# A change to a kernel

A Trainium2 kernel in raw Bass. Each change is traced through the code before it is run; then its result is given, and at the end why.

## The inputs

From the reference program:

~~~python
D_MODEL = 1024
BATCH = 1
SEQ = 512
DEPTH = 2
CHUNK = 64
HEAD_DIM = 64
CONV_WIDTH = 4
ROPE_THETA = 10000.0
EPS = 1e-6
N_BRANCH = 4
LRU_WIDTH = D_MODEL
LRU_BLOCKS = D_MODEL // HEAD_DIM
LRU_BLOCK = LRU_WIDTH // LRU_BLOCKS
LRU_C = 8.0
SSD_WIDTH = D_MODEL
SSD_HEAD_DIM = 64
SSD_HEADS = SSD_WIDTH // SSD_HEAD_DIM
SSD_GROUPS = 2
SSD_STATE = 128
SSD_CONV_CH = SSD_WIDTH + 2 * SSD_GROUPS * SSD_STATE
SWA_HEADS = D_MODEL // HEAD_DIM
SWA_KV_HEADS = 4
SWA_WIDTH = SWA_HEADS * HEAD_DIM
SWA_KV_WIDTH = SWA_KV_HEADS * HEAD_DIM
WINDOW = 128
WINDOW_CHUNKS = WINDOW // CHUNK
DIFF_HEADS = D_MODEL // (2 * HEAD_DIM)
DIFF_WIDTH = DIFF_HEADS * 2 * HEAD_DIM
Q_BLOCK = 128
IN_SIZES = (LRU_WIDTH, LRU_WIDTH,
            SSD_WIDTH, SSD_CONV_CH, SSD_HEADS,
            SWA_WIDTH, SWA_KV_WIDTH, SWA_KV_WIDTH, SWA_WIDTH,
            DIFF_WIDTH, DIFF_WIDTH, DIFF_WIDTH, DIFF_WIDTH,
            N_BRANCH * D_MODEL)
D_IN = sum(IN_SIZES)
~~~

The reference program's inputs, by name, type and shape:

~~~text
x: float32 [1, 512, 1024]
pre_norm_g: float32 [2, 1024]
w_in: float32 [2, 1024, 15376]
b_merge: float32 [2, 4096]
lru_conv_w: float32 [2, 4, 1024]
lru_conv_b: float32 [2, 1024]
lru_w_r: float32 [2, 16, 64, 64]
lru_b_r: float32 [2, 1024]
lru_w_i: float32 [2, 16, 64, 64]
lru_b_i: float32 [2, 1024]
lru_lambda: float32 [2, 1024]
ssd_conv_w: float32 [2, 4, 1536]
ssd_conv_b: float32 [2, 1536]
ssd_dt_bias: float32 [2, 16]
ssd_a_log: float32 [2, 16]
ssd_d: float32 [2, 16]
ssd_norm_g: float32 [2, 1024]
swa_sinks: float32 [2, 16]
diff_lq1: float32 [2, 64]
diff_lk1: float32 [2, 64]
diff_lq2: float32 [2, 64]
diff_lk2: float32 [2, 64]
diff_norm_g: float32 [2, 128]
w_branch: float32 [2, 4, 1024, 1024]
w_out: float32 [2, 1024, 1024]
post_norm_g: float32 [2, 1024]
~~~

## The kernel

This version passes the check below. Parts that the changes do not touch are left out, as marked.

~~~python
import math
from contextlib import ExitStack
import numpy as np
import concourse.bass as bass
from concourse import mybir
F32 = mybir.dt.float32
F16 = mybir.dt.float16
BF16 = mybir.dt.bfloat16
ACT = mybir.ActivationFunctionType
ALU = mybir.AluOpType
AX = mybir.AxisListType.X
P = 128
D = 1024
S = 512
L = 2
KT = D // P
ST = S // P
# ... lines 18 to 31 left out
PANELS = []
# ... lines 33 to 54 left out
SLOT = {(k, i): p for p, (k, i, _, _) in enumerate(PANELS)}
OUT0 = SLOT[("out", 0)]
LOADS = []
for _p in range(OUT0):
    LOADS += [_p] + ([OUT0 + _p - (OUT0 - 7)] if OUT0 - 7 <= _p < OUT0 - 3 else [])
LOAD_OF = {p: n for n, p in enumerate(LOADS)}
VECTOR_FREES = {"xa", "conv", "ga", "z", "gc", "gd", "br", "out"}
ROTATED = ("kc", "qc", "qd", "kd")
SSD_SLOT = [16, 17, 18, 19, 21, 22, 23, 24]
# ... lines 64 to 66 left out
DIFF0 = SLOT[("qd", 0)] + 5
DIFF_END = {DIFF0 + 4 * h + 4: h for h in range(4)}
CONV_SLOTS = [p for p in range(NP) if PANELS[p][0] in ("xa", "conv")]
GATES_AT = 2
# ... lines 71 to 79 stand in the diff
    "act_free": 68, "cols_in": 32, "conv_first": 20, "conv_silu": 12, "conv_tanh": 12, "cs_done": 1, "cs_ready": 1,
    "dec_ready": 1, "df_T": 32, "df_Tr": 32, "df_a": 32, "df_e": 32, "df_m": 32, "df_n": 4, "df_nT": 8, "df_o": 32,
    "df_or": 32, "df_s": 32, "df_sq": 4, "df_y": 8, "dt_raw": 1, "cs_rows": 1, "rows_out": 16, "seg_in0": 64, "seg_in1": 64, "dta_ready": 1, "dve_free": 92,
    "fin_ss": 4, "fin_sum": 4, "first_cols": 2, "first_hi": 2, "first_in": 16, "first_lo": 2, "first_par": 3,
    "first_turned": 1, "gate_ready": 32, "h_hi": 16, "h_lo": 16, "hi_done": 79, "lam_e": 2, "lo_done": 79,
    "load0": 624, "lru_a2": 8, "lru_beta": 4, "lru_bw": 8, "lru_gates": 8, "lru_par": 1, "lru_v": 8, "lru_vv": 8,
# ... lines 86 to 92 stand in the diff
}
ENTERED_BY_PARTS = {"xn_T", "h_hi", "h_lo"}
def at(name, n, layer):
    return (layer - (name in ENTERED_BY_PARTS)) * PER_LAYER[name] + n
def product_steps(p):
# ... lines 98 to 102 left out
        return 8, 9
    if p in SSD_SLOT:
# ... lines 105 to 111 stand in the diff
    return PANELS[tile // 2][0] in VECTOR_FREES
def act_frees(tile):
# ... lines 114 to 119 left out
    return sum(PANELS[t // 2][0] in ("ga", "z", "gc", "gd", "mg") for t in range(tile))
# ... lines 121 to 124 left out
    return sum(PANELS[t // 2][0] in ("ga", "z", "gc", "gd") for t in range(tile + 1))
def conv_tiles(p):
    return 2 * sum(q < p for q in CONV_SLOTS)
K_ID, K_TRI, K_ONES, K_COS, K_SIN = 0, 128, 256, 384, 896
K_KEPT = 1408
K_ML, K_MR, K_N = 1408, 1536, 1792
A_G, A_BM, A_CW, A_CB, A_BR, A_BI, A_LAM, A_N = 0, 8, 40, 72, 80, 88, 96, 104
B_CW, B_CB, B_NG, B_DG, B_N = 0, 48, 60, 68, 69
R_DTB, R_AL, R_D, R_SINK, R_LQ, R_LI, R_N = 0, 16, 32, 48, 64, 320, 322
def program(nc, x, w_in, w_branch, w_out, w_r, w_i, cols_a, cols_b, rows, post_g, consts, out):
    ctx = ExitStack()
    with ctx:
# ... lines 137 to 140 left out
        M = sb("M", [P, 8, S])
        ys = sb("ys", [P, 2, 4096])
        X = sb("X", [P, 11264])
        Y = sb("Y", [P, 8416])
# ... lines 145 to 148 left out
        K = sb("K", [P, K_KEPT])
# ... lines 150 to 154 left out
        small = sb("small", [P, 141])
        taps = sb("taps", [P, 80])
        sums = nc.dram_tensor("sums", (L, HD, P), F32, kind="Internal").ap()
        PS = ctx.enter_context(nc.psum_tensor("PS", [P, 8, 512], F32))
        ident, tri, ones = (K[:, a:a + P] for a in (K_ID, K_TRI, K_ONES))
# ... lines 160 to 194 left out
        wbd = Y[:, 3072:5120].rearrange("p (t r n) -> p t r n", t=8, r=2)
        dtw = Y[:, 2048:2176].rearrange("p (k n) -> p k n", k=KT)
        dtws = Y[:, 2176:2304].bitcast(F16).rearrange("p (h k n) -> p h k n", h=2, k=KT)
        seg = [Y[:, 3072:4096].rearrange("p (j l) -> p j l", j=8), M[:, 6:8, :].rearrange("p u (j l) -> p (u j) l", j=4)]
# ... lines 199 to 205 stand in the diff
        csT = Y[0:HD, 7680:7808]
        dE = Y[:, 0:2048].rearrange("p (e t n) -> p e t n", e=2, t=2)
        dA = Y[:, 2048:3072].rearrange("p (e n) -> p e n", e=2)
        dPT = Y[:, 3072:4096].rearrange("p (e n) -> p e n", e=2)
# ... lines 210 to 213 left out
        Mseq = M[:, :, :].rearrange("p a b -> p (a b)").rearrange("p (s n) -> p s n", s=ST)
# ... lines 215 to 225 left out
        eps = small[:, 68:69]
# ... lines 227 to 237 left out
        names = ["cols_in", "first_in", "step_in", "second_in", "rows_in", "first_turned", "first_cols", "first_hi",
                 "first_lo", "first_par", "xn_ready", "stored", "wbd_zero", "wbd_in", "post_in", "load0", "load1",
                 "hi_done", "lo_done", "tile_done", "act_free", "dve_free", "gate_ready", "act_chain", "dve_chain",
                 "pool_chain", "xn_T", "h_hi", "h_lo", "dt_raw", "sp_in", "sp_exp", "dta_ready", "cs_done",
# ... lines 242 to 252 stand in the diff
        x_in = [s["x_in0"], s["x_in1"], s["x_in2"], s["x_in3"]]
        early, late = slice(0, 3 * P), slice(3 * P, S)
        def split_part(p, h):
            if p < OUT0:
# ... lines 257 to 267 left out
        def load_columns(sp, of_layer):
            sp.dma_start(rowsA, cols_a[of_layer:of_layer + 1].rearrange("a r p -> (a r) p")).then_inc(s["cols_in"], 16)
            sp.dma_start(rowsB, cols_b[of_layer:of_layer + 1].rearrange("a r p -> (a r) p")).then_inc(s["cols_in"], 16)
# ... lines 271 to 285 left out
        def whole_at(k):
            return PS[:, (4, 5, 6, 7, 2, 3, 4, 5)[k]]
# ... lines 288 to 291 left out
        def start_columns(act, layer):
            act.wait_ge(s["first_turned"], at("first_turned", 1, layer))
            act.activation(colA[:, :], PS[:, 4, 0:A_N], ACT.Copy).then_inc(s["first_cols"], 1)
            act.activation(colB[:, :], PS[:, 5, 0:B_N], ACT.Copy).then_inc(s["first_cols"], 1)
# ... lines 296 to 325 left out
        def turned_lo(dve, layer, last):
            for k in range(KT):
                dve.wait_ge(s["h_hi"], at("h_hi", KT * last + k + 1, layer))
                tokens = late if last else early
                dve.scalar_tensor_tensor(out=hT[:, 1, k, tokens], in0=turned_at(k, last), scalar=colA[:, A_G + k:A_G + k + 1],
                                         in1=hT[:, 0, k, tokens], op0=ALU.mult, op1=ALU.subtract).then_inc(s["h_lo"], 1)
        block_guard = nc.Block()
# ... lines 333 to 342 stand in the diff
            load_rows(sp, 0)
            sp.dma_start(Y[:, 0:K_N - K_KEPT], consts[:, K_KEPT:K_N]).then_inc(s["masks_in"], 16)
            sp.dma_start(K[:, K_COS:K_KEPT], consts[:, K_COS:K_KEPT]).then_inc(s["tables_in"], 16)
# ... lines 346 to 411 left out
        def _(pe):
            pe.wait_ge(s["consts_in"], 16)
            start_tensor(pe, 0)
            def one_layer(layer, nxt):
# ... lines 416 to 559 left out
                def between(p):
                    if p == 0:
                        pe.wait_ge(s["first_lo"], at("first_lo", 2, layer))
                        for q in range(ST):
                            for k in range(KT):
                                o = PS[:, 4, 16 * q:16 * q + 16]
                                mm(o, hT[:, 0, k, q * P:q * P + P], dtws[:, 0, k, :], k == 0, False)
                                mm(o, hT[:, 0, k, q * P:q * P + P], dtws[:, 1, k, :], False, False)
# ... lines 568 to 575 stand in the diff
                        mm(PS[:, 6, 0:64], ones, d, True, True)
                        mm(PS[0:HD, 7, 0:P], d, tri, True, True).then_inc(s["cs_done"], 1)
                    if p in SSD_SLOT:
                        q = SSD_SLOT.index(p)
                        g, c = divmod(q, 4)
                        pe.wait_ge(s["ssd_mt"], at("ssd_mt", q + 1, layer))
                        pe.wait_ge(s["ssd_x"], at("ssd_x", q + 1, layer))
                        for j in range(8):
                            mm(PS[:, 4, HD * j:HD * j + HD], est[:, j, :], xdt[:, j, :], True, True)
                        if c > 0:
                            pe.wait_ge(s["ssd_st"], at("ssd_st", 3 * g + c, layer))
# ... lines 587 to 611 left out
                def gates(p):
                    if p > 0 and PANELS[p - 1][0] == "ga":
                        for u in range(2):
                            t = 2 * PANELS[p - 1][1] + u
                            if t == 0:
# ... lines 617 to 625 stand in the diff
                            pe.wait_ge(s["dve_free"], at("dve_free", dve_frees(2 * SLOT[("xa", t // 2)] + u), layer))
                            mm(PS[:, 4 + 2 * u, :], wbd[:, t, 0, :], cbuf[:, u, :], True, True)
                            mm(PS[:, 5 + 2 * u, :], wbd[:, t, 1, :], cbuf[:, u, :], True, True).then_inc(s["lru_gates"], 1)
                def middle(p):
                    if p in TURN_OF:
                        i = TURN_OF[p]
                        for u in range(2):
# ... lines 633 to 639 stand in the diff
                                pe.wait_ge(s["ssd_st"], at("ssd_st", SSD_SLOT.index(p) + 1, layer))
                            src = BT[:, u, :] if i == 8 else wbuf[:, u, :]
                            for q in range(ST):
                                last = pe.transpose(PS[:, 5 + 2 * u, q * P:q * P + P], src[:, q * P:q * P + P], ident)
                            last.then_inc(s["xt_done"], 1)
                    if p in SSD_END:
                        g = SSD_END[p]
                        pe.wait_ge(s["ssd_norm"], at("ssd_norm", g + 1, layer))
                        pe.wait_ge(s["ssd_y"], at("ssd_y", 4 * g + 4, layer))
# ... lines 649 to 670 left out
                def turn(of, k):
                    if k == 0:
                        pe.wait_ge(s["xn_ready"], at("xn_ready", 3, of))
                        pe.wait_ge(s["first_cols"], at("first_cols", 2, of))
# ... lines 675 to 679 left out
                def turn_last(k):
                    if k == 0:
                        pe.wait_ge(s["xn_ready"], at("xn_ready", 4, layer))
# ... lines 683 to 701 stand in the diff
                        for u in range(2):
                            mm(PS[:, u], weight(0, k, u), hT[:, 0, k, :], k == 0, False)
                    for k in range(6, KT):
                        turn_whole(k)
# ... lines 706 to 758 left out
        def _(act):
            def square_x(q):
# ... lines 761 to 764 left out
                act.activation(nss[:, q:q + 1], nss[:, q:q + 1], ACT.Sqrt, scale=1.0 / D, bias=eps).then_inc(s["first_ss"], 1)
# ... lines 766 to 773 stand in the diff
            act.activation(wsp[:, 0, 0], stage[:, 0], ACT.Copy, scale=WS).then_inc(s["first_hi"], 1)
            for k in range(KT):
                act.wait_ge(s["whole_T"], k + 1)
                act.activation(hT[:, 0, k, :], whole_at(k), ACT.Copy, scale=colA[:, A_G + k:A_G + k + 1]).then_inc(s["whole_hi"], 1)
            act.wait_ge(s["step_in"], at("step_in", 16, 0))
            act.activation(dtws[:, 0], dtw, ACT.Copy, scale=WS).then_inc(s["first_hi"], 1)
            second_scalar(act, 0)
            chain = [0]
            def one_layer(layer, nxt):
                def link(ins):
                    chain[0] += 1
                    ins.then_inc(s["act_chain"], 1)
                    act.wait_ge(s["act_chain"], chain[0])
                def split_hi(n):
                    p = LOADS[n]
                    if n >= NS:
                        act.wait_ge(load[n % NS], at("load0", 16 * (n // NS), layer))
                    if NB <= p < OUT0:
                        act.wait_ge(s["tile_done"], at("tile_done", 2 * (p - NB + 1), layer))
                    act.activation(split_part(p, 0), stage[:, n % NS], ACT.Copy, scale=WS).then_inc(s["hi_done"], 1)
                def copy(o, i, scale=1.0):
                    return act.activation(o, i, ACT.Copy, scale=scale)
                def evacuate(p, u):
                    kind, i, _, _ = PANELS[p]
                    tile = 2 * p + u
                    bank = PS[:, tile % 4]
                    act.wait_ge(s["tile_done"], at("tile_done", tile + 1, layer))
                    if kind in ("ga", "z", "gc", "gd", "mg"):
                        n = gate_writes(tile)
                        if n >= 2:
                            act.wait_ge(s["dve_free"], at("dve_free", dve_frees(gate_user(n - 2)), layer))
                        if kind == "mg":
                            bm = halfA[:, A_BM + 2 * i + u:A_BM + 2 * i + u + 1]
                            act.activation(G[:, u], bank, ACT.Tanh, scale=0.5 * IWS, bias=bm).then_inc(s["act_free"], 1)
                        else:
                            act.activation(G[:, u], bank, ACT.Tanh, scale=0.5 * IWS).then_inc(s["gate_ready"], 1)
                    elif kind in ("xa", "conv"):
                        n = conv_tiles(p) + u
                        if 2 <= n < 10:
                            act.wait_ge(s["lru_ww"], at("lru_ww", n - 1, layer))
                        if n >= 10:
                            act.wait_ge(s["conv_silu"], at("conv_silu", n - 8 - 1, layer))
                        if kind == "xa":
                            t = 2 * i + u
                            tap, bias = tapsA[:, 24 + t:25 + t], colA[:, A_CB + t:A_CB + t + 1]
                        else:
                            t = i + u
                            tap, bias = tapsB[:, 36 + t:37 + t], colB[:, B_CB + t:B_CB + t + 1]
                        if p == 0:
                            act.wait_ge(s["first_par"], at("first_par", 3, layer))
                        act.activation(cbuf[:, u, :], bank, ACT.Identity, scale=tap, bias=bias).then_inc(s["conv_first"], 1)
                    elif kind in ROTATED:
                        n = rope_index(p)
                        if n >= 1:
                            act.wait_ge(s["rope_done"], at("rope_done", n, layer))
                        if kind == "qd" and i == 0:
                            act.wait_ge(s["y_lo"], at("y_lo", 24, layer))
                        copy(rraw[:, u, :], bank, IWS if kind in ("kc", "kd") else IWS / 8).then_inc(s["act_free"], 1)
                    elif kind in ("vc", "vd"):
                        if kind == "vd" and i >= 2:
                            act.wait_ge(s["df_o"], at("df_o", 8 * (i - 1), layer))
                        dst = vC if kind == "vc" else vD[i % 2]
                        copy(dst[:, 2 * u:2 * u + 2, :].rearrange("p c n -> p (c n)"), bank, IWS).then_inc(s["act_free"], 1)
                    elif kind == "out":
                        square = 3072 + S * (2 * i + u)
                        act.activation(Y[:, square:square + S], bank, ACT.Square, accum_out=part[:, i, u:u + 1]).then_inc(s["out_sq"], 1)
                def square(g, c):
                    act.wait_ge(s["ssd_y"], at("ssd_y", 4 * g + c + 1, layer))
                    link(act.activation(squares, z[g][:, c, :], ACT.Square, accum_out=gss[:, c:c + 1]))
# ... lines 843 to 852 stand in the diff
                def exponentials(p):
# ... lines 854 to 870 left out
                def before(p):
# ... lines 872 to 891 left out
                    if p > 0 and PANELS[p - 1][0] == "conv":
                        for u in range(2):
# ... lines 894 to 897 left out
                            act.activation(rbuf[:, u, :], cbuf[:, u, :], ACT.Tanh, scale=0.5).then_inc(s["conv_tanh"], 1)
                    if SWA0 <= p < SWA0 + 8:
                        for e in range(2):
                            n = 2 * (p - SWA0) + e
                            act.wait_ge(s["sw_m"], at("sw_m", n + 1, layer))
                            for g in range(4):
                                act.activation(sE[:, e, g, :], PS[:, 4 + 2 * e, P * g:P * g + P],
                                               ACT.Exp, bias=sm[:, e, g:g + 1], accum_out=ssum[:, e, g:g + 1])
                            act.activation(sd[:, e], sd[:, e], ACT.Exp).then_inc(s["sw_e"], 1)
                    if p in DIFF_END:
# ... lines 908 to 913 stand in the diff
                        act.wait_ge(s["lru_vv"], at("lru_vv", 2 * j + 2, layer))
                        act.activation(vbuf, vbuf, ACT.Sqrt).then_inc(s["lru_beta"], 1)
                    if p == 0:
                        act.wait_ge(s["sp_in"], at("sp_in", 1, layer))
                        link(act.activation(ea, rowp[:, R_AL:R_AL + 16], ACT.Exp))
                        act.activation(spw[:, 2, :], spw[:, 1, :], ACT.Exp).then_inc(s["sp_exp"], 1)
# ... lines 920 to 922 left out
                    if p == MIXES_IN:
                        act.wait_ge(s["lam_e"], at("lam_e", 1, layer))
                        act.activation(lsum, lsum, ACT.Exp).then_inc(s["lam_e"], 1)
# ... lines 926 to 940 left out
                def middle(p):
# ... lines 942 to 959 left out
                    if p in SSD_END:
                        g = SSD_END[p]
                        for t in range(4):
# ... lines 963 to 972 stand in the diff
                            n = 2 * (p - DIFF0) + e
                            act.wait_ge(s["df_o"], at("df_o", n + 1, layer))
                            copy(dO[:, n % 8, :], PS[:, 5 + 2 * e, 0:P])
                            if n >= 2:
# ... lines 977 to 982 stand in the diff
                    if kind == "qc" and i >= 2:
                        act.wait_ge(s["sw_s"], at("sw_s", 4 * (i - 1), layer))
                    if kind in ("qd", "kd") and i >= 2:
                        act.wait_ge(s["df_s"], at("df_s", 8 * (i - 1), layer))
                    if kind == "qc" and i == 0:
                        act.wait_ge(s["ssd_out"], at("ssd_out", 8, layer))
                    act.wait_ge(s["rope_done"], at("rope_done", rope_index(p - 1) + 1, layer))
                    for t in range(2):
                        copy(dst[HD * t:HD * t + HD, t], by_chunks(kind, rcos[HD * t:HD * t + HD])).then_inc(s["rope_hi"], 1)
                def after(p):
                    if SWA0 < p <= SWA0 + 8:
                        for e in range(2):
                            n = 2 * (p - 1 - SWA0) + e
                            j, i = divmod(n, 4)
                            act.wait_ge(s["sw_y"], at("sw_y", n + 1, layer))
                            if n == 0:
                                act.wait_ge(s["tile_done"], at("tile_done", 2 * (SLOT[("br", 3)] + 1), layer))
                            copy(Y_HI[0][:, 2 * j:2 * j + 2, i * P:i * P + P], sy[:, e]).then_inc(s["y_hi"], 1)
                    if PANELS[p][0] == "br" and PANELS[p][1] >= 12:
                        i = PANELS[p][1] - 12
                        for u in range(2):
                            act.wait_ge(s["m_acc"], at("m_acc", 16 + 2 * i + u + 1, layer))
                            if i == 0 and u == 0:
                                act.wait_ge(s["tile_done"], at("tile_done", 2 * (SLOT[("br", 11)] + 1), layer))
                            copy(Y_HI[0][:, 2 * i + u, :], M[:, 2 * i + u, :], 1.0 / P).then_inc(s["m_hi"], 1)
                for p in range(NP):
# ... lines 1009 to 1023 stand in the diff
                        act.wait_ge(s["fin_sum"], at("fin_sum", q + 1, layer))
                        act.activation(ss[:, q:q + 1], ss[:, q:q + 1], ACT.Sqrt, scale=1.0 / D, bias=eps64).then_inc(s["fin_ss"], 1)
                        if nxt:
                            act.wait_ge(s["x_new"], at("x_new", q + 1, layer))
                            link(act.activation(ys[:, 1, D * q:D * q + D], xres[:, q, :], ACT.Square, accum_out=nss[:, q:q + 1]))
                            act.activation(nss[:, q:q + 1], nss[:, q:q + 1], ACT.Sqrt, scale=1.0 / D, bias=eps).then_inc(s["pre_ss"], 1)
# ... lines 1030 to 1039 left out
        def _(dve):
# ... lines 1041 to 1044 left out
                dve.tensor_scalar(Mseq[:, q, :], xres[:, q, :], nrin[:, q:q + 1], None, ALU.mult).then_inc(s["xn_ready"], 1)
# ... lines 1046 to 1063 left out
            def one_layer(layer, nxt):
                def link(ins):
                    chain[0] += 1
                    ins.then_inc(s["dve_chain"], 1)
                    dve.wait_ge(s["dve_chain"], chain[0])
                def stt(o, a, c, b, op0, op1):
                    return dve.scalar_tensor_tensor(out=o, in0=a, scalar=c, in1=b, op0=op0, op1=op1)
                def tt(o, a, b, op):
                    return dve.tensor_tensor(o, a, b, op)
                def split_lo(n):
                    p = LOADS[n]
                    dve.wait_ge(s["hi_done"], at("hi_done", n, layer))
                    stt(split_part(p, 1), stage[:, n % NS], WS, split_part(p, 0), ALU.mult, ALU.subtract).then_inc(s["lo_done"], 1)
# ... lines 1077 to 1081 left out
                def evacuate(p, u):
                    kind, i, _, _ = PANELS[p]
                    tile = 2 * p + u
                    bank = PS[:, tile % 4]
                    if kind in ("ga", "z", "gc", "gd"):
                        dve.wait_ge(s["gate_ready"], at("gate_ready", gate_uses(tile), layer))
                        if kind == "ga":
                            dst, g, b = gbuf[:, u, :], G[:, u], bank
                        elif kind == "z":
                            dst = z[i // 2][:, 2 * u:2 * u + 2, PW * (i % 2):PW * (i % 2) + PW]
                            g, b = G[:, u].rearrange("p (c n) -> p c n", c=2), bank.rearrange("p (c n) -> p c n", c=2)
                        else:
                            if kind == "gc" and i >= 2 and u == 0:
                                dve.wait_ge(s["sw_y"], at("sw_y", 4 * (i - 1), layer))
                            dst, g, b = (gC if kind == "gc" else gD)[i % 2][:, u, :], G[:, u], bank
                        stt(dst, g, 1.0, b, ALU.add, ALU.mult).then_inc(s["dve_free"], 1)
                    elif kind in ("xa", "conv"):
                        dve.wait_ge(s["conv_first"], at("conv_first", conv_tiles(p) + u + 1, layer))
                        if kind == "xa":
                            convolve(u, bank, tapsA, 2 * i + u, 8)
                        else:
                            convolve(u, bank, tapsB, i + u, 12)
                        dve.wait_ge(s["dve_free"], at("dve_free", dve_frees(tile), layer))
                    elif kind == "br":
                        dve.wait_ge(s["act_free"], at("act_free", act_frees(tile - 2), layer))
                        dve.wait_ge(s["tile_done"], at("tile_done", tile + 1, layer))
                        if i < 4:
                            dst = M[:, 2 * i + u, :]
                        else:
                            n = 2 * (i - 4) + u
                            if n >= 2:
                                dve.wait_ge(s["m_acc"], at("m_acc", n - 1, layer))
                            dst = T[:, S * u:S * u + S]
                        stt(dst, G[:, u], 1.0, bank, ALU.add, ALU.mult).then_inc(s["dve_free"], 1)
                    if u == 1 and kind in ROTATED:
                        dve.wait_ge(s["act_free"], at("act_free", act_frees(2 * p + 1), layer))
                        n = rope_index(p)
                        if n == 0:
                            dve.wait_ge(s["tables_in"], 16)
                        if n >= 1:
                            dve.wait_ge(s["rope_hi"], at("rope_hi", 2 * n, layer))
                            dve.wait_ge(s["rope_lo"], at("rope_lo", 2 * n, layer))
                        link(tt(rcos, rraw, cosT.unsqueeze(1).to_broadcast([P, 2, S]), ALU.mult))
# ... lines 1125 to 1160 left out
                def decays(p):
                    if p in SSD_SLOT:
                        q = SSD_SLOT.index(p)
# ... lines 1164 to 1170 stand in the diff
                        link(dve.reciprocal(grin, gss))
                        link(dve.tensor_scalar(grin, grin, 1.0 / P, None, ALU.mult))
                        tt(z[g], z[g], grin.unsqueeze(2).to_broadcast([P, ST, S]), ALU.mult).then_inc(s["ssd_norm"], 1)
                def before(p):
                    if p > 0 and PANELS[p - 1][0] == "ga":
                        j = PANELS[p - 1][1]
                        for u in range(2):
                            t = 2 * j + u
                            dve.wait_ge(s["lru_a2"], at("lru_a2", t + 1, layer))
                            stt(vbuf[:, u, :], rbuf[:, u, :], 1.0, vbuf[:, u, :], ALU.add, ALU.mult).then_inc(s["lru_vv"], 1)
                            dve.wait_ge(s["lru_w"], at("lru_w", t + 1, layer))
                            stt(wbuf[:, u, :], wbuf[:, u, :], 1.0, cbuf[:, u, :], ALU.add, ALU.mult).then_inc(s["lru_ww"], 1)
# ... lines 1183 to 1236 left out
                def between(p):
                    if p == 0:
                        dve.wait_ge(s["rows_in"], at("rows_in", 16, layer))
                        dve.wait_ge(s["dt_raw"], at("dt_raw", 1, layer))
                        bias = rowp[:, R_DTB:R_DTB + 16].unsqueeze(1).to_broadcast([P, ST, 16])
# ... lines 1242 to 1250 left out
                    if p == MIXES_IN:
# ... lines 1252 to 1256 left out
                        dve.tensor_reduce(lsum, prod, AX, ALU.add).then_inc(s["lam_e"], 1)
# ... lines 1258 to 1260 left out
                        link(stt(ng2, colB[:, B_DG:B_DG + 1], 1.0 / P, rowp[:, R_LI + 1:R_LI + 2], ALU.mult, ALU.mult))
                        for t in range(2):
                            own = slice(HD * t, HD * t + HD)
                            sinks = rowp[:, R_SINK:R_SINK + 16].rearrange("p (h t) -> p h t", t=2)
# ... lines 1265 to 1272 stand in the diff
                        q = SSD_SLOT.index(p)
                        g, c = divmod(q, 4)
                        yf = yt.rearrange("p j n -> p (j n)")
                        dve.wait_ge(s["ssd_out"], at("ssd_out", q + 1, layer))
                        if c == 0:
                            dve.tensor_copy(state.rearrange("p j n -> p (j n)"), PS[:, 5, :]).then_inc(s["ssd_st"], 1)
                        elif c < 3:
                            link(tt(state, state, cdec[:, c, 8 * g:8 * g + 8].unsqueeze(2).to_broadcast([P, 8, HD]), ALU.mult))
                            tt(state.rearrange("p j n -> p (j n)"), state.rearrange("p j n -> p (j n)"), PS[:, 5, :], ALU.add)\
                                .then_inc(s["ssd_st"], 1)
# ... lines 1283 to 1312 left out
                def head_norm(p):
                    if p in DIFF_END:
# ... lines 1315 to 1317 left out
                        tt(dO, dO, drs.unsqueeze(2).to_broadcast([P, 8, P]), ALU.mult).then_inc(s["df_n"], 1)
                def after(p):
                    if PANELS[p][0] == "br" and PANELS[p][1] >= 12:
                        i = PANELS[p][1] - 12
                        for u in range(2):
                            dve.wait_ge(s["m_hi"], at("m_hi", 2 * i + u + 1, layer))
                            stt(Y_LO[0][:, 2 * i + u, :], M[:, 2 * i + u, :], 1.0 / P, Y_HI[0][:, 2 * i + u, :], ALU.mult, ALU.subtract)\
                                .then_inc(s["m_lo"], 1)
                for p in range(NP):
# ... lines 1327 to 1333 stand in the diff
                    before(p)
                    if attention or p in DIFF_END:
# ... lines 1336 to 1338 left out
                    if attention:
# ... lines 1340 to 1348 stand in the diff
                        if nxt and q == 3:
# ... lines 1350 to 1352 left out
                        def gained(u):
                            half_q = slice(S * u, S * u + S)
                            tt(Mseq[:, q, half_q], PS[:, (2 * p + u) % 4], pg[:, half_q], ALU.mult).then_inc(s["dve_free"], 1)
# ... lines 1356 to 1358 left out
                        tt(ss[:, q:q + 1], part[:, q, 0:1], part[:, q, 1:2], ALU.add).then_inc(s["fin_sum"], 1)
# ... lines 1360 to 1372 left out
                            dve.tensor_scalar(Mseq[:, q, :], xres[:, q, :], nrin[:, q:q + 1], None, ALU.mult).then_inc(s["xn_ready"], 1)
# ... lines 1374 to 1383 left out
        def _(pool):
            def one_layer(layer, nxt):
                def tt(o, a, b, op):
                    return pool.tensor_tensor(o, a, b, op)
                def rope(p):
                    n = rope_index(p)
                    if n == 0:
# ... lines 1391 to 1405 stand in the diff
                    pool.wait_ge(s["rope_hi"], at("rope_hi", 2 * n + 2, layer))
# ... lines 1407 to 1409 left out
                    for t in range(2):
                        own = slice(HD * t, HD * t + HD)
                        dst = {"kc": kloC[own, t], "qc": rlo[own], "qd": rlo[own], "kd": kloD[i % 2][own, t]}[kind]
                        tt(by_chunks(kind, dst), by_chunks(kind, rcos[own]), hi[own, t], ALU.subtract).then_inc(s["rope_lo"], 1)
# ... lines 1414 to 1417 left out
                for p in range(NP):
# ... lines 1419 to 1425 left out
                    if p in SSD_SLOT:
                        q = SSD_SLOT.index(p)
                        g, c = divmod(q, 4)
                        if q > 0:
                            pool.wait_ge(s["ssd_out"], at("ssd_out", q, layer))
                            pool.wait_ge(s["ssd_y"], at("ssd_y", q, layer))
                        if c == 0:
                            pool.wait_ge(s["xt_read"], at("xt_read", 6 + 4 * g, layer))
                            pool.wait_ge(s["dec_ready"], at("dec_ready", 1, layer))
                            pool.wait_ge(s["dta_ready"], at("dta_ready", 1, layer))
                        xv = xs[g][:, c, :].rearrange("p (j n) -> p j n", j=8)
                        def head(v):
                            return v.unsqueeze(2).to_broadcast([P, 8, HD])
                        hs = slice(8 * g, 8 * g + 8)
                        tt(xdt, xv, head(dtv[:, c, hs]), ALU.mult).then_inc(s["pool_chain"], 1)
# ... lines 1441 to 1450 stand in the diff
                    if p in SCAN_SLOT:
                        for u in range(2):
                            t = 2 * SCAN_SLOT[p] + u
                            pool.wait_ge(s["y_hi"], at("y_hi", t + 1, layer))
                            tt(Y_LO[0][:, t, :], hbuf[:, u, :], Y_HI[0][:, t, :], ALU.subtract).then_inc(s["y_lo"], 1)
                    if p == SWA0 - 1:
                        pool.wait_ge(s["ssd_T"], at("ssd_T", 8, layer))
                        pool.wait_ge(s["act_free"], at("act_free", act_frees(2 * SLOT[("vc", 0)] + 1), layer))
                        pool.tensor_copy(vE[0:HD], vC[0:HD]).then_inc(s["sw_vE"], 1)
                        pool.wait_ge(s["sw_vE"], at("sw_vE", 1, layer))
                        pool.tensor_copy(vE[HD:P, 1:ST], vC[HD:P, 0:ST - 1]).then_inc(s["sw_vE"], 1)
# ... lines 1462 to 1490 left out
    return sum(PANELS[q][0] in ROTATED for q in range(p))
# ... lines 1492 to 1532 left out
~~~

## The check

Each version is built for the chip and then run in the instruction-level simulator with its race detector on. The run must end, and the outputs must be finite and agree with the reference within bounds. A version can fail by a data race, a semaphore race, a deadlock, NaN or inf, wrong values, a read of memory that it has not written, or a refusal by the build. The simulator fills memory that was never written with NaN and refuses most reads of bytes that still belong to an earlier tile.

## Change 1, to the kernel above

~~~diff
--- before.py
+++ after.py
@@ -71,9 +71,9 @@
 SCAN_SLOT = {(SLOT[("vc", 0)] if _j == 3 else SLOT[("ga", _j)] + 2): _j for _j in range(4)}
 LOCAL_OUT_AT = 8
 HEADS_AT = 14
-SUMS_IN = SLOT[("ga", 1)]
+SUMS_IN = SLOT[("conv", 10)]
 ROWS_OUT_AT = SUMS_IN + 5
-ROWS_IN_AT = {SLOT[("vc", 0)] + 1: 0, SLOT[("vc", 0)] + 3: 1}
+ROWS_IN_AT = {SUMS_IN + 6: 0, SUMS_IN + 7: 1}
 ROWS_IN_AT.update({SSD_SLOT[_q] + 3: _q + 2 for _q in range(6)})
 MIXES_IN = SLOT[("ga", 2)]
 PER_LAYER = {
@@ -86,7 +86,7 @@
     "lru_w": 8, "lru_ww": 8, "lru_y": 8, "m_acc": 24, "m_hi": 8, "m_lo": 8, "out_sq": 8, "pool_chain": 8,
     "post_in": 16, "pre_ss": 4, "rope_dma": 832, "rope_done": 13, "rope_hi": 26, "rope_lo": 26, "rope_sin": 13,
     "rope_stack": 576, "rows_in": 16, "second_in": 16, "sp_exp": 1, "sp_in": 1, "ssd_T": 8, "ssd_exp": 8, "ssd_g": 8,
-    "ssd_mt": 8, "ssd_norm": 2, "ssd_out": 8, "ssd_read": 8, "ssd_ss": 2, "ssd_st": 6, "ssd_tri": 8, "ssd_diff": 8, "ssd_x": 8,
+    "ssd_mt": 8, "ssd_norm": 2, "ssd_out": 8, "ssd_read": 8, "ssd_ss": 2, "ssd_st": 6, "ssd_x": 8,
     "ssd_y": 8, "step_in": 16, "sw_T": 16, "sw_Ta": 16, "sw_e": 16, "sw_m": 16, "sw_n": 16, "sw_o": 16, "sw_s": 16,
     "sw_vE": 3, "sw_y": 16, "tile_done": 160, "wbd_in": 64, "wbd_zero": 1, "x_new": 4, "xn_T": 16, "xn_ready": 4,
     "xt_done": 10, "xt_read": 10, "y_hi": 32, "y_lo": 32, "yb_hi": 8, "yb_lo": 8,
@@ -105,7 +105,9 @@
         return 11, 14
     return 8, 12
 def splits_in(p):
-    if p == 0 or p + 1 >= OUT0:
+    if p == 0:
+        return range(LOAD_OF[2], LOAD_OF[3])
+    if p == 1 or p + 1 >= OUT0:
         return range(0)
     return range(LOAD_OF[p + 1], LOAD_OF[p + 2] if p + 2 < OUT0 else len(LOADS))
 def freed_by_vector(tile):
@@ -199,7 +201,7 @@
         est = Y[:, 4096:5120].rearrange("p (j l) -> p j l", j=8)
         xdt, xw, state, yt = (Y[:, 5120 + 512 * i:5632 + 512 * i].rearrange("p (j n) -> p j n", j=8) for i in range(4))
         gm = Y[:, 7168:7296]
-        dtv, dta, cs, ecs, dend, cdec = (Y[:, 7296 + 64 * i:7360 + 64 * i].rearrange("p (c j) -> p c j", c=ST) for i in range(6))
+        dtv, dta, ncs, ecs, dend, cdec = (Y[:, 7296 + 64 * i:7360 + 64 * i].rearrange("p (c j) -> p c j", c=ST) for i in range(6))
         spw = Y[:, 7680:8400].rearrange("p (i n) -> p i n", n=72)
         ea = Y[:, 8400:8416]
         inter = Y[:, 7680:8192].rearrange("p (j n) -> p j n", j=8)
@@ -242,11 +244,11 @@
                  "cs_ready", "dec_ready", "lru_par", "conv_first", "lru_gates", "lru_a", "lru_v", "lru_w", "lru_a2",
                  "lru_vv", "lru_ww", "lru_beta", "lru_bw", "lru_y", "y_hi", "y_lo", "conv_tanh", "conv_silu",
                  "xt_done", "xt_read", "rope_dma", "rope_sin", "rope_done", "rope_hi", "rope_lo", "rope_stack",
-                 "ssd_tri", "ssd_x", "ssd_g", "ssd_exp", "ssd_mt", "ssd_y", "ssd_read", "ssd_out", "ssd_st",
+                 "ssd_x", "ssd_g", "ssd_exp", "ssd_mt", "ssd_y", "ssd_read", "ssd_out", "ssd_st",
                  "ssd_ss", "ssd_norm", "ssd_T", "yb_hi", "yb_lo", "sw_vE", "sw_s", "sw_m", "sw_e", "sw_n", "sw_T",
                  "sw_Ta", "sw_o", "sw_y", "lam_e", "df_s", "df_m", "df_e", "df_a", "df_T", "df_Tr", "df_o", "df_or",
                  "df_sq", "df_n", "df_nT", "df_y", "m_acc", "m_hi", "m_lo", "out_sq", "fin_sum", "fin_ss", "x_new",
-                 "pre_ss", "cs_rows", "rows_out", "seg_in0", "seg_in1", "ssd_diff"]
+                 "pre_ss", "cs_rows", "rows_out", "seg_in0", "seg_in1"]
         s = {n: ctx.enter_context(nc.semaphore(n)) for n in kept + names}
         load = [s["load0"], s["load1"]]
         seg_in = [s["seg_in0"], s["seg_in1"]]
@@ -333,10 +335,11 @@
         block = block_guard.__enter__()
         @block.sync
         def _(sp):
-            sp.dma_start(K[:, 0:K_COS], consts[:, 0:K_COS]).then_inc(s["consts_in"], 16)
-            load_columns(sp, 0)
             for q in range(ST):
                 sp.dma_start(xres[:, q, :], x[0, q * P:q * P + P, :]).then_inc(x_in[q], 16)
+                if q == 0:
+                    sp.dma_start(K[:, 0:K_COS], consts[:, 0:K_COS]).then_inc(s["consts_in"], 16)
+                    load_columns(sp, 0)
             sp.dma_start(stage[:, 0], panel_source(0, 0)).then_inc(s["first_in"], 16)
             sp.dma_start(stage[:, 1], panel_source(1, 0)).then_inc(s["second_in"], 16)
             load_step(sp, 0)
@@ -568,8 +571,8 @@
                                 last = mm(o, hT[:, 1, k, q * P:q * P + P], dtws[:, 0, k, :], False, k == KT - 1)
                         last.then_inc(s["dt_raw"], 1)
                     if p == SUMS_IN:
-                        pe.wait_ge(s["lru_v"], at("lru_v", 2, layer))
-                        pe.wait_ge(s["lru_w"], at("lru_w", 2, layer))
+                        pe.wait_ge(s["lru_v"], at("lru_v", 8, layer))
+                        pe.wait_ge(s["lru_w"], at("lru_w", 8, layer))
                         pe.wait_ge(s["dta_ready"], at("dta_ready", 1, layer))
                         d = dta.rearrange("p c j -> p (c j)")
                         mm(PS[:, 5, 0:64], tri, d, True, True)
@@ -617,9 +620,6 @@
                                 pe.wait_ge(s["wbd_in"], at("wbd_in", 64, layer))
                                 pe.wait_ge(s["dt_raw"], at("dt_raw", 1, layer))
                                 pe.wait_ge(s["dta_ready"], at("dta_ready", 1, layer))
-                            if t == 2:
-                                pe.wait_ge(s["dec_ready"], at("dec_ready", 1, layer))
-                                pe.wait_ge(s["cs_rows"], at("cs_rows", 1, layer))
                             if t >= 2:
                                 pe.wait_ge(s["lru_w"], at("lru_w", t - 1, layer))
                                 pe.wait_ge(s["lru_v"], at("lru_v", t - 1, layer))
@@ -633,7 +633,8 @@
                             n = [8, 0, 2, 4, 6].index(i) * 2 + u
                             pe.wait_ge(s["conv_silu"], at("conv_silu", conv_tiles(SLOT[("conv", i)]) - 8 + 1 + u, layer))
                             if n == 0:
-                                pe.wait_ge(s["lru_w"], at("lru_w", 8, layer))
+                                pe.wait_ge(s["dec_ready"], at("dec_ready", 1, layer))
+                                pe.wait_ge(s["cs_rows"], at("cs_rows", 1, layer))
                             if n >= 2:
                                 pe.wait_ge(s["xt_read"], at("xt_read", n - 1, layer))
                             if p in SSD_SLOT and u == 0:
@@ -683,19 +684,23 @@
                     pe.wait_ge(s["h_lo"], at("h_lo", KT + k - 3, layer))
                     pe.transpose(turned_at(k, 1), Mseq[:, 3, k * P:k * P + P], ident).then_inc(s["xn_T"], 1)
                 def turn_whole(k):
-                    if k == 0:
-                        pe.wait_ge(s["xn_ready"], at("xn_ready", 4, 0))
-                        pe.wait_ge(s["first_cols"], at("first_cols", 2, 0))
-                    if k >= 6:
-                        pe.wait_ge(s["whole_lo"], k - 5)
+                    pe.wait_ge(s["whole_lo"], k - 5)
                     for q in range(ST):
                         last = pe.transpose(whole_at(k)[:, P * q:P * q + P], Mseq[:, q, k * P:k * P + P], ident)
                     last.then_inc(s["whole_T"], 1)
+                def turn_quarter(q):
+                    pe.wait_ge(s["xn_ready"], at("xn_ready", q + 1, 0))
+                    if q == 0:
+                        pe.wait_ge(s["first_cols"], at("first_cols", 2, 0))
+                    for k in range(6):
+                        one = pe.transpose(whole_at(k)[:, P * q:P * q + P], Mseq[:, q, k * P:k * P + P], ident)
+                        if q == ST - 1:
+                            one.then_inc(s["whole_T"], 1)
                 def first_product():
                     def weight(h, k, u):
                         return wsp[:, 0, h, k, P * u:P * u + P]
-                    for k in range(6):
-                        turn_whole(k)
+                    for q in range(ST):
+                        turn_quarter(q)
                     pe.wait_ge(s["first_hi"], at("first_hi", 1, 0))
                     for k in range(6):
                         pe.wait_ge(s["whole_hi"], k + 1)
@@ -766,8 +771,8 @@
             act.wait_ge(s["eps_set"], 1)
             act.activation(small[:, 100:101], eps, ACT.Sqrt)
             square_x(0)
+            start_columns(act, 0)
             square_x(1)
-            start_columns(act, 0)
             square_x(2)
             square_x(3)
             act.wait_ge(s["first_in"], at("first_in", 16, 0))
@@ -843,10 +848,15 @@
                 def decays(p):
                     if p in SSD_SLOT:
                         q = SSD_SLOT.index(p)
-                        act.wait_ge(s["ssd_tri"], at("ssd_tri", q + 1, layer))
+                        g, c = divmod(q, 4)
+                        act.wait_ge(seg_in[q % 2], at("seg_in0", 16 * (q // 2 + 1), layer))
+                        if q == 0:
+                            act.wait_ge(s["cs_ready"], at("cs_ready", 1, layer))
                         if q > 0:
                             act.wait_ge(s["ssd_out"], at("ssd_out", q, layer))
-                        act.activation(est, seg[q % 2], ACT.Exp).then_inc(s["ssd_exp"], 1)
+                        for j in range(8):
+                            last = act.activation(est[:, j, :], seg[q % 2][:, j, :], ACT.Exp, bias=ncs[:, c, 8 * g + j:8 * g + j + 1])
+                        last.then_inc(s["ssd_exp"], 1)
                     if p in SSD_END:
                         square(SSD_END[p], ST - 1)
                         act.activation(gss, gss, ACT.Sqrt, scale=1.0 / (512 * P * P), bias=eps).then_inc(s["ssd_ss"], 1)
@@ -908,6 +918,7 @@
                         mean = dss[:, DIFF_END[p] % 2]
                         act.wait_ge(s["df_or"], at("df_or", 8 * DIFF_END[p] + 8, layer))
                         act.activation(mean, mean, ACT.Sqrt, scale=1.0 / P, bias=eps).then_inc(s["df_sq"], 1)
+                        act.activation(small[:, 100:101], eps, ACT.Exp)
                 def between(p):
                     if p > 0 and PANELS[p - 1][0] == "ga":
                         j = PANELS[p - 1][1]
@@ -963,10 +974,10 @@
                             f = 4 * g + t
                             act.wait_ge(s["ssd_T"], at("ssd_T", f + 1, layer))
                             copy(Y_HI[1][:, f, :], PS[:, 4 + t, :], colB[:, B_NG + f:B_NG + f + 1]).then_inc(s["yb_hi"], 1)
-                    if p > 0 and PANELS[p - 1][0] in ROTATED:
+                    turned = p > 0 and PANELS[p - 1][0] in ROTATED
+                    if turned and p not in DIFF_END:
                         rotated_hi(p)
                     if p in DIFF_END:
-                        act.activation(small[:, 100:101], eps, ACT.Exp)
                         act.wait_ge(s["df_nT"], at("df_nT", 2 * DIFF_END[p] + 2, layer))
                     if DIFF0 <= p < DIFF0 + 16:
                         for e in range(2):
@@ -977,6 +988,8 @@
                                 act.wait_ge(s["df_or"], at("df_or", n - 1, layer))
                             act.activation(dsq[:, e], PS[:, 5 + 2 * e, 0:P], ACT.Square, accum_out=dss[:, (n // 8) % 2, n % 8:n % 8 + 1])\
                                 .then_inc(s["df_or"], 1)
+                    if turned and p in DIFF_END:
+                        rotated_hi(p)
                 def rotated_hi(p):
                     kind, i = PANELS[p - 1][0:2]
                     dst = {"kc": kC, "qc": qC[i % 2], "qd": qD[i % 2], "kd": kD[i % 2]}[kind]
@@ -1009,15 +1022,21 @@
                     decays(p)
                     exponentials(p)
                     local_turned(p)
-                    for n in splits_in(p):
-                        split_hi(n)
+                    if p > 0:
+                        for n in splits_in(p):
+                            split_hi(n)
                     before(p)
                     evacuate(p, 0)
+                    if p == 0:
+                        evacuate(p, 1)
+                        for n in splits_in(p):
+                            split_hi(n)
                     between(p)
                     middle(p)
                     if nxt and p == OUT0 + 3:
                         turned_hi(act, nxt, 0)
-                    evacuate(p, 1)
+                    if p > 0:
+                        evacuate(p, 1)
                     after(p)
                     if p >= OUT0:
                         q = p - OUT0
@@ -1164,7 +1183,7 @@
                         dve.wait_ge(s["ssd_g"], at("ssd_g", q + 1, layer))
                         link(tt(gm, PS[:, 4, 0:P], tri, ALU.mult))
                         dve.wait_ge(s["ssd_exp"], at("ssd_exp", q + 1, layer))
-                        tt(est, est, gm.unsqueeze(1).to_broadcast([P, 8, P]), ALU.mult).then_inc(s["ssd_mt"], 1)
+                        stt(est, est, 1.0, gm.unsqueeze(1).to_broadcast([P, 8, P]), ALU.min, ALU.mult).then_inc(s["ssd_mt"], 1)
                     if p in SSD_END:
                         g = SSD_END[p]
                         dve.wait_ge(s["ssd_ss"], at("ssd_ss", g + 1, layer))
@@ -1265,8 +1284,8 @@
                             link(dve.tensor_copy(sinkP[own], sinks[own, :, t]))
                     if p == SUMS_IN:
                         dve.wait_ge(s["cs_done"], at("cs_done", 1, layer))
-                        link(dve.tensor_copy(cs.rearrange("p c j -> p (c j)"), PS[:, 5, 0:64]))
-                        tt(dend.rearrange("p c j -> p (c j)"), PS[:, 6, 0:64], cs.rearrange("p c j -> p (c j)"), ALU.subtract)\
+                        link(dve.tensor_scalar(ncs.rearrange("p c j -> p (c j)"), PS[:, 5, 0:64], -1.0, None, ALU.mult))
+                        tt(dend.rearrange("p c j -> p (c j)"), PS[:, 6, 0:64], ncs.rearrange("p c j -> p (c j)"), ALU.add)\
                             .then_inc(s["cs_ready"], 1)
                         dve.tensor_copy(csT, PS[0:HD, 7, 0:P]).then_inc(s["cs_rows"], 1)
                     if p in SSD_SLOT:
@@ -1327,7 +1346,7 @@
                     scores_in(p)
                     decays(p)
                     attention = DIFF0 <= p < DIFF0 + 16 or SWA0 <= p < SWA0 + 8
-                    if not attention:
+                    if not attention and p > 0:
                         for n in splits_in(p):
                             split_lo(n)
                     scans(p)
@@ -1340,9 +1359,14 @@
                         for n in splits_in(p):
                             split_lo(n)
                     evacuate(p, 0)
+                    if p == 0:
+                        evacuate(p, 1)
+                        for n in splits_in(p):
+                            split_lo(n)
                     between(p)
                     middle(p)
-                    evacuate(p, 1)
+                    if p > 0:
+                        evacuate(p, 1)
                     after(p)
                     if p >= OUT0:
                         q = p - OUT0
@@ -1391,15 +1415,6 @@
                         pool.wait_ge(s["tables_in"], 16)
                     pool.wait_ge(s["rope_dma"], at("rope_dma", 64 * (n + 1), layer))
                     tt(rswap, rswap, sinT.unsqueeze(1).to_broadcast([P, 2, S]), ALU.mult).then_inc(s["rope_sin"], 1)
-                def segments(q):
-                    g, c = divmod(q, 4)
-                    here = cs[:, c, 8 * g:8 * g + 8].unsqueeze(2).to_broadcast([P, 8, P])
-                    if q == 0:
-                        pool.wait_ge(s["cs_ready"], at("cs_ready", 1, layer))
-                    pool.wait_ge(seg_in[q % 2], at("seg_in0", 16 * (q // 2 + 1), layer))
-                    tt(seg[q % 2], seg[q % 2], here, ALU.subtract).then_inc(s["ssd_diff"], 1)
-                    pool.wait_ge(s["ssd_diff"], at("ssd_diff", q + 1, layer))
-                    tt(seg[q % 2], seg[q % 2], tri.unsqueeze(1).to_broadcast([P, 8, P]), ALU.mult).then_inc(s["ssd_tri"], 1)
                 def rotated_lo(p):
                     kind, i = PANELS[p][0:2]
                     n = rope_index(p)
@@ -1441,10 +1456,6 @@
                         tt(yt, xv, head(rowp[:, R_D + 8 * g:R_D + 8 * g + 8]), ALU.mult)
                         pool.wait_ge(s["pool_chain"], at("pool_chain", q + 1, layer))
                         tt(xw, xdt, head(dend[:, c, hs]), ALU.mult).then_inc(s["ssd_x"], 1)
-                        if q < 7:
-                            segments(q + 1)
-                    if p + 1 == SSD_SLOT[0]:
-                        segments(0)
                     if p > 0 and PANELS[p - 1][0] in ROTATED:
                         rope(p - 1)
                         rotated_lo(p - 1)
~~~

### Trace

1. The hunks in order.
- Constants: `SUMS_IN` moves from the `ga` 1 slot to the `conv` 10 slot. `ROWS_OUT_AT` follows it, and the first two row loads go to `SUMS_IN + 6` and `+ 7`.
- `PER_LAYER` and `names` lose `ssd_tri` and `ssd_diff`.
- `splits_in`: panel 2 is split at p=0 instead of p=1.
- `cs` becomes `ncs`, at the same bytes of `Y`.
- SP: the constants and columns load after `xres` 0.
- PE: the sums wait on `lru_v` and `lru_w` 8. The `t == 2` waits go, and the n=0 turn waits on `dec_ready` and `cs_rows`.
- PE: whole turns become quarters on banks 4, 5, 6, 7, 2, 3.
- ACT: `start_columns` moves earlier, and eight biased `Exp` per slot replace one.
- ACT: a dummy `Exp` moves, and `rotated_hi` comes later in `DIFF_END` slots.
- ACT and DVE: at p=0 both tiles are evacuated before the split.
- DVE: `min` then `mult` on `est`; `ncs` is negated; `dend` is an addition.
- Pool: `segments` is removed.

2. Start-up loads. `consts_in` and `cols_in` keep their 16-steps, and each `x_in[q]` is its own semaphore, so queue order carries no meaning. ACT now does `square_x(0)`, then `start_columns`, which waits `first_turned` 1. PE needs `consts_in` to begin, and the SP issues that right after `xres` 0 with no wait in the printed lines. Nothing in that chain depends on `square_x(1)`.

3. Quarter turns. For q=0, PE waits `xn_ready` 1 and `first_cols` 2, then writes columns 0:128 of banks 4, 5, 6, 7, 2, 3. `start_columns` reads banks 4 and 5, and its two increments are exactly `first_cols` 2, so those reads precede the overwrite. q=1 waits 2, and q=3 waits 4 and increments `whole_T` once for each of k=0..5, giving 6. ACT reads `whole_at(k)` only after `whole_T` k+1, when all four quarters of that bank are complete, because the Trainium skill's TensorE page has matmuls start and complete in program order. The DVE writes `Mseq[:, q, :]` with one increment per q, so quarter q reads only finished data. Then `turn_whole(6)` waits `whole_lo` 1 before reusing bank 4, and `turn_whole(7)` waits 2 for bank 5, as `k - 5` gave before.

4. Split order. `LOADS` starts 0, 1, 2, so p=0 yields n=2 and p=1 yields nothing; no load is split twice or lost. `split_hi(2)` waits load 16 and then, if NB is 2, `tile_done` 2. Could that stall? ACT has already evacuated tile 1, which waits `tile_done` 2 itself. DVE `split_lo(2)` waits `hi_done` 2, which ACT issues before its `between(0)`. ACT's `between(0)` needs `sp_in` from DVE's `between(0)`, and DVE reaches that after `split_lo(2)`. There is no cycle among these. Evacuating tile 1 waits `first_par` 3, already met for tile 0, and `conv_first` 2 from ACT. PE's tile order and the SP loop are left out; the printed `between(0)` of PE waits `first_lo` and nothing printed from the later parts of p=0.

5. The moved sums. PE at `SUMS_IN` writes banks 5, 6 and 7. Gate results sat in banks 4 to 7, and ACT's last reads are counted by `lru_v` and `lru_w`; both now wait 8, so all eight gate tiles are drained. The removed `t == 2` waits protected gate writes from sums that came earlier; the gates now precede the sums. The next writer of banks 5 and 7 is the n=0 turn, which waits `dec_ready` and `cs_rows`. The latter follows DVE's reads of banks 5, 6 and 7, DVE's queue being FIFO. The dropped `lru_w` 8 wait is covered if the sums precede that turn on PE. The reverse order would be a deadlock, but `PANELS` and `TURN_OF` are left out, so it is not claimed.

6. Row loads. `seg[0]` is Y 3072:4096, inside `wbd` (3072:5120). PE's last `wbd` read precedes the sums, which wait `lru_w` 8; `cs_rows` follows the sums. Rows return through `sums`, so a row DMA waiting on its rows comes after those reads. The SP lines holding these waits are left out. A dictionary collision with `SSD_SLOT[0] + 3` = 19 would need `SUMS_IN` at 12 or more; the printed lines do not give the slot.

7. `ncs`. DVE writes `-PS5` under `link`, then `dend = PS6 + ncs`, equal to the old `PS6 - cs`, with one PSUM tensor input, legal for VectorE. `cs_ready` comes after the linked write, so it covers `ncs`. No printed reader of the old name remains; the decay exponentials are in left-out lines.

8. `est`. For q=0, ACT waits `seg_in0` 16 and `cs_ready` 1; for q=1, `seg_in1` 16; for q=2, `seg_in0` 32; for q=7, `seg_in1` 64. Each matches the wait removed from Pool. From q=1 it also waits `ssd_out` q, so PE has finished with `est` of the slot before. Bias `ncs[:, c, 8 * g + j : +1]` is [P,1] fp32 in SBUF: at q=0, j=0 it is column 0 of c=0; at q=7, j=7 it is column 15 of c=3. That is `exp(seg - cs)`, the same difference as before. The increment rides on the eighth activation, and ScalarE is FIFO, so it covers the other seven for DVE and for the reload of `seg`.

9. The mask is no longer applied before the `Exp`. On the unmasked side the argument is at most zero, so `min` with 1.0 changes nothing beyond a table rounding. On the masked side the argument is positive and may be large. Does that spoil the result? `gm` was multiplied by `tri` and is zero there, and `min` caps `est` at 1 first, so even infinity gives 1 × 0 = 0. No infinity times zero arises. An argument above about 88 would put a transient infinity in `est`. The check demands finite outputs; whether it also objects to a transient depends on decay magnitudes and the simulator, neither printed. DVE's `stt` has in0 and in1 in SBUF from partition 0, so quadrants agree.

10. Removed Pool work. The printed waits on `ssd_tri` and `ssd_diff` vanish with their increments. `pool_chain` still gains one per q, 8 per layer.

11. Differential heads. At p = DIFF0 + 4, ACT copies `df_o` results before `rotated_hi`. Does PE's `df_o` at that slot need the panel rotated there? `rotated_hi` handles panel p-1, while the heads of a group end at this slot; its own `df_s` 8(i-1) wait shows that earlier scores release the buffer. DVE waits `rope_hi` only in its u=1 rotated evacuation, late in the slot, and ACT's `rotated_hi` still precedes its own `evacuate(p, 1)`. The PE score lines are left out; the printed waits close no cycle. The dummy `Exp` writes only `small` 100, a column whose printed accesses are all ACT dummy writes.

12. Weighing: no printed line yields a certain fault. The riskiest new access is ACT's direct read of `seg` and `ncs`, closed by `act.wait_ge(seg_in[q % 2], ...)` and the `cs_ready` wait. The remaining risks are a transient infinity before the `ALU.min`, and left-out slot order around `SUMS_IN`. The forecast is a pass.

Verdict before the run: it passes the check (chance of passing: 69 in 100).

### Result

The version produced NaN or inf.

~~~text
NonfiniteError: dt.float32@Y_set+3968:[[8416, 128], [1, 128]]_acted has 39 nonfinite elements, 0.238037109375%
~~~

## Trying a fix

Step 9 found it. `Y_set+3968`, 128 columns wide, is `seg[0][:, 7, :]`, the operand of a j=7 `Exp`; 39 of 16384 (0.238%) overflowed, not whole 128-element rows or columns. The cap must precede `Exp`; the DVE, holding `ncs`, can cap all eight heads in one instruction.

~~~diff
--- before.py
+++ after.py
@@ -87,5 +87,5 @@
     "post_in": 16, "pre_ss": 4, "rope_dma": 832, "rope_done": 13, "rope_hi": 26, "rope_lo": 26, "rope_sin": 13,
     "rope_stack": 576, "rows_in": 16, "second_in": 16, "sp_exp": 1, "sp_in": 1, "ssd_T": 8, "ssd_exp": 8, "ssd_g": 8,
-    "ssd_mt": 8, "ssd_norm": 2, "ssd_out": 8, "ssd_read": 8, "ssd_ss": 2, "ssd_st": 6, "ssd_x": 8,
+    "ssd_mt": 8, "ssd_norm": 2, "ssd_out": 8, "ssd_read": 8, "ssd_ss": 2, "ssd_st": 6, "ssd_x": 8, "ssd_cap": 8,
     "ssd_y": 8, "step_in": 16, "sw_T": 16, "sw_Ta": 16, "sw_e": 16, "sw_m": 16, "sw_n": 16, "sw_o": 16, "sw_s": 16,
     "sw_vE": 3, "sw_y": 16, "tile_done": 160, "wbd_in": 64, "wbd_zero": 1, "x_new": 4, "xn_T": 16, "xn_ready": 4,
@@ -245,5 +245,5 @@
                  "lru_vv", "lru_ww", "lru_beta", "lru_bw", "lru_y", "y_hi", "y_lo", "conv_tanh", "conv_silu",
                  "xt_done", "xt_read", "rope_dma", "rope_sin", "rope_done", "rope_hi", "rope_lo", "rope_stack",
-                 "ssd_x", "ssd_g", "ssd_exp", "ssd_mt", "ssd_y", "ssd_read", "ssd_out", "ssd_st",
+                 "ssd_x", "ssd_cap", "ssd_g", "ssd_exp", "ssd_mt", "ssd_y", "ssd_read", "ssd_out", "ssd_st",
                  "ssd_ss", "ssd_norm", "ssd_T", "yb_hi", "yb_lo", "sw_vE", "sw_s", "sw_m", "sw_e", "sw_n", "sw_T",
                  "sw_Ta", "sw_o", "sw_y", "lam_e", "df_s", "df_m", "df_e", "df_a", "df_T", "df_Tr", "df_o", "df_or",
@@ -850,5 +850,5 @@
                         q = SSD_SLOT.index(p)
                         g, c = divmod(q, 4)
-                        act.wait_ge(seg_in[q % 2], at("seg_in0", 16 * (q // 2 + 1), layer))
+                        act.wait_ge(s["ssd_cap"], at("ssd_cap", q + 1, layer))
                         if q == 0:
                             act.wait_ge(s["cs_ready"], at("cs_ready", 1, layer))
@@ -856,5 +856,5 @@
                             act.wait_ge(s["ssd_out"], at("ssd_out", q, layer))
                         for j in range(8):
-                            last = act.activation(est[:, j, :], seg[q % 2][:, j, :], ACT.Exp, bias=ncs[:, c, 8 * g + j:8 * g + j + 1])
+                            last = act.activation(est[:, j, :], seg[q % 2][:, j, :], ACT.Exp, scale=-1.0, bias=ncs[:, c, 8 * g + j:8 * g + j + 1])
                         last.then_inc(s["ssd_exp"], 1)
                     if p in SSD_END:
@@ -1181,4 +1181,8 @@
                     if p in SSD_SLOT:
                         q = SSD_SLOT.index(p)
+                        g, c = divmod(q, 4)
+                        dve.wait_ge(seg_in[q % 2], at("seg_in0", 16 * (q // 2 + 1), layer))
+                        here = ncs[:, c, 8 * g:8 * g + 8].unsqueeze(2).to_broadcast([P, 8, P])
+                        stt(seg[q % 2], seg[q % 2], -1.0, here, ALU.mult, ALU.max).then_inc(s["ssd_cap"], 1)
                         dve.wait_ge(s["ssd_g"], at("ssd_g", q + 1, layer))
                         link(tt(gm, PS[:, 4, 0:P], tri, ALU.mult))
~~~

The DVE stores `max(-seg, ncs)`, so `Exp` with scale -1 and bias `ncs` sees `min(seg - cs, 0)` and cannot overflow; the unmasked side keeps its value. `ssd_cap` gains 8 per layer and orders the write before ACT's reads. The new risk is ACT waiting on the DVE's slot start; the DVE already waited there for `ssd_exp`, so a cycle is unlikely. A fault hidden behind the infinity remains possible. Chance of passing: 83 in 100.

The patched version passed the check.

The run confirms that capping the argument ahead of the `Exp` ends the infinity and that the DVE's new place in the chain closes no cycle; the patched version was not run on a chip. The SP lines that reload `seg` are left out, so that each reload stays behind the DVE's new pass rests on the run. The patch cures the fault. It gives up ACT's `Exp` straight from the loaded `seg`: each slot adds a DVE pass, which ACT awaits. The `ALU.min` on `est`, left in place, is no longer needed to bound it.

## Why change 1 failed

The deciding rule is the check's: a version fails by "NaN or inf", and here the value refused is an activation's result inside the kernel, not an output. Before the change, Pool's `tt(seg[q % 2], seg[q % 2], tri...` set the masked differences to 0 ahead of the `Exp`.

On a chip (not run) the harm is likely nil: the Trainium skill's ScalarE page has `Exp` turn +Inf into +Inf, and min(inf, 1) × 0 is 0.

The trace in hindsight. Step 9 found the place and then let it go: it called it unsettled whether the check objects to a transient. The check lists "NaN or inf" as a failure without limiting it to outputs, and the first result settles it. Resting on "1 × 0 = 0" tested only the final value, while the activation's own result comes first.

What remained open was magnitude, and no printed line bounds it. Step 12 listed the infinity as a remaining risk, yet ranked the read of `seg` and `ncs` as the riskiest access; the result names that `Exp`'s operand, but for its value and not for its order.

The recounted waits in steps 3, 7 and 8 hold.

To carry over. When a change moves a mask or clamp from before an `Exp` to after it, bound the argument on the masked side wherever it can overflow: under a check that rejects inf on the way, a later `min` or zero multiply comes too late.
